# A change to a kernel

A Trainium2 kernel in raw Bass. Each change is traced through the code before it is run; then its result is given, and at the end why.

## The inputs

From the reference program:

~~~python
D_MODEL = 1024
BATCH = 1
SEQ = 1024
DEPTH = 2
CHUNK = 64
N_MIXERS = 2
EPS = 1e-6
SGU_BLOCK = 128
GMLP_HIDDEN = 2 * D_MODEL
SGU_GROUPS = 8
SGU_GROUP_DIM = GMLP_HIDDEN // SGU_GROUPS
N_HEADS = 16
HEAD_DIM = D_MODEL // N_HEADS
LEFT_CHUNKS = 8
BAND = (LEFT_CHUNKS + 1) * CHUNK
REL_MIN = -(CHUNK - 1)
REL_MAX = 128
N_REL = REL_MAX - REL_MIN + 1
D_FF = -(-(8 * D_MODEL) // (3 * 256)) * 256
N_A = (DEPTH + 1) // 2
N_B = DEPTH // 2
kernel_name = "hybrid_gmlp_chunkattn_trunk"
_drawn_inputs = setup_inputs
def setup_inputs(seed: int = 0) -> dict:
    key = jax.random.key(seed)
    ks = jax.random.split(key, 16)
    f32 = jnp.float32
    def nrm(k, shape, scale):
        return jax.random.normal(k, shape, f32) * scale
    return {
        "x": jax.random.normal(ks[0], (BATCH, SEQ, D_MODEL), f32),
        "norm_mix_g": 1.0 + nrm(ks[1], (DEPTH, D_MODEL), 0.05),
        "norm_ffn_g": 1.0 + nrm(ks[2], (DEPTH, D_MODEL), 0.05),
        "final_g": 1.0 + nrm(ks[3], (D_MODEL,), 0.05),
        "a_w_in": nrm(ks[4], (N_A, D_MODEL, 2 * GMLP_HIDDEN), D_MODEL ** -0.5),
        "a_v_gain": 1.0 + nrm(ks[5], (N_A, GMLP_HIDDEN), 0.05),
        "a_w_s": nrm(ks[6], (N_A, SGU_GROUPS, SGU_BLOCK, SGU_BLOCK), 0.5 * SGU_BLOCK ** -0.5),
        "a_b_s": 1.0 + nrm(ks[7], (N_A, SGU_GROUPS, SGU_BLOCK), 0.1),
        "a_w_out": nrm(ks[8], (N_A, GMLP_HIDDEN, D_MODEL), GMLP_HIDDEN ** -0.5),
        "b_w_qkv": nrm(ks[9], (N_B, D_MODEL, 3 * N_HEADS * HEAD_DIM), D_MODEL ** -0.5),
        "b_rel_bias": nrm(ks[10], (N_B, N_HEADS, N_REL), 0.5),
        "b_w_out": nrm(ks[11], (N_B, N_HEADS * HEAD_DIM, D_MODEL), (N_HEADS * HEAD_DIM) ** -0.5),
        "ffn_w_gate": nrm(ks[12], (DEPTH, D_MODEL, D_FF), D_MODEL ** -0.5),
        "ffn_w_up": nrm(ks[13], (DEPTH, D_MODEL, D_FF), D_MODEL ** -0.5),
        "ffn_w_down": nrm(ks[14], (DEPTH, D_FF, D_MODEL), D_FF ** -0.5),
    }
def setup_inputs(seed=0):
    import zlib
    import numpy as np
    out = dict(_drawn_inputs(seed))
    spreads = {}
    factors = {'a_v_gain': 4.039}
    for name, (base, spread) in spreads.items():
        noise = np.random.default_rng([zlib.crc32(name.encode()), seed]).standard_normal(out[name].shape)
        drawn = base * np.exp(spread * noise) if base else spread * noise
        out[name] = __import__('jax').numpy.asarray(drawn.astype(out[name].dtype))
    for name, factor in factors.items():
        out[name] = (out[name] * factor).astype(out[name].dtype)
    return out
~~~

## The kernel

This version passes the check below. Parts that the changes do not touch are left out, as marked.

~~~python
from contextlib import ExitStack
import concourse.bass as bass
from concourse import mybir
F32 = mybir.dt.float32
F32R = mybir.dt.float32r
ALU = mybir.AluOpType
ACT = mybir.ActivationFunctionType
P = 128
SEQ = 1024
D = 1024
KT = D // P
HALF = SEQ // 2
NH2 = SEQ // HALF
# ... lines 14 to 16 left out
GMLP = 2 * D
GROUPS = 8
GDIM = GMLP // GROUPS
# ... lines 20 to 24 left out
LEFT = 8 * CHUNK // P
WIN = (LEFT + 1) * P
N_REL = 192
SHIFT = P
# ... lines 29 to 45 left out
def ge(eng, sem, value):
    if isinstance(value, int) and value <= 0:
        return
    eng.wait_ge(sem, value)
# ... lines 50 to 54 left out
def trunk(nc, x_t, gains, v_gain, w_s_t, b_s, rel_rev, ident_d, w_units, out_t):
# ... lines 56 to 58 left out
    with ExitStack() as ctx:
        def sb(name, shape, dt=F32, at=ctx):
            return at.enter_context(nc.sbuf_tensor(name, shape, dt))
        def sem(name):
            return ctx.enter_context(nc.semaphore(name))
        bank = [ctx.enter_context(nc.psum_tensor(f"bank{i}", [P, 512], F32)) for i in range(4)]
        scores = ctx.enter_context(nc.psum_tensor("scores", [P, 1024], F32))
        probs_t = ctx.enter_context(nc.psum_tensor("probs_t", [P, 1024], F32))
# ... lines 67 to 74 left out
        with ExitStack() as n:
            acc = sb("acc", [P, HALF], F32, n)
            full = [sb(f"full{i}", [P, HALF], F32, n) for i in range(2)]
            rstd = [sb(f"rstd{h}", [P, HALF], F32, n) for h in range(NH2)]
        pt_hi, pt_lo = ([sb(f"pt_{name}0", [P, 2 * WIN // P, P], F32R)] for name in ("hi", "lo"))
        ones = sb("ones", [P, P])
        ident = sb("ident", [P, P])
        gain = sb("gain", [P, 5, KT])
        vgain = sb("vgain", [P, GMLP // P])
        eps = sb("eps", [P, 1])
# ... lines 85 to 100 stand in the diff
            ws_lo = sb("ws_lo", [P, P], F32R, a)
            bs = sb("bs", [P, P], F32, a)
        with ExitStack() as f:
            w_hi += [sb(f"w_hi{i}", [P, UNIT], F32R, f) for i in (4, 5)]
            w_lo += [sb(f"w_lo{i}", [P, UNIT], F32R, f) for i in (4, 5)]
            h_hi = sb("h_hi", [P, 2, SEQ], F32R, f)
            h_lo = sb("h_lo", [P, 2, SEQ], F32R, f)
        q2 = sb("q2", [P, 2, SEQ], F32R)
        k2_hi = sb("k2_hi", [P, 2, SEQ], F32R)
# ... lines 110 to 116 stand in the diff
        o_full = sb("o_full", [P, HALF])
        o_hi = sb("o_hi", [P, HALF], F32R)
        o_lo = sb("o_lo", [P, HALF], F32R)
        rel = v_raw[0][0:HEADS, :, :].rearrange("p t n -> p (t n)")[:, 0:N_REL]
        rel_pad = v_raw[1][0:HEADS, :, :].rearrange("p t n -> p (t n)")[:, 0:REV]
# ... lines 122 to 124 left out
        x_in = [[sem(f"x_in{h}_{k}") for k in range(KT)] for h in range(NH2)]
# ... lines 126 to 129 left out
        sq_done, acc_done, mean_done = sem("sq_done"), sem("acc_done"), sem("mean_done")
# ... lines 131 to 135 left out
        v_in = [sem(f"v_in{i}") for i in range(NH2)]
        ws_in, ws_masked, ws_hi_done, ws_lo_done = sem("ws_in"), sem("ws_masked"), sem("ws_hi_done"), sem("ws_lo_done")
        vs_hi, vs_lo = sem("vs_hi"), sem("vs_lo")
        mix_done = sem("mix_done")
        class Hidden:
            def __init__(self, name):
                self.mm = sem(name + "_mm")
# ... lines 143 to 148 left out
        hid = {"G": Hidden("g"), "F1": Hidden("f1"), "F2": Hidden("f2")}
        p_done, p_read = sem("p_done"), sem("p_read")
        p_hi = sem("p_hi")
        qk_done, biased, neg_done, exp_done = sem("qk_done"), sem("biased"), sem("neg_done"), sem("exp_done")
        inv_done, normed, t_done = sem("inv_done"), sem("normed"), sem("t_done")
        pt_hi_done, pt_lo_done, pv_done = sem("pt_hi_done"), sem("pt_lo_done"), sem("pv_done")
        o_hi_done, o_lo_done = sem("o_hi_done"), sem("o_lo_done")
        o_moved, o_added = sem("o_moved"), sem("o_added")
# ... lines 157 to 160 left out
        def r32(ap):
            return ap.bitcast(F32)
# ... lines 163 to 165 left out
        def x_final(eng, n, h, k):
# ... lines 167 to 169 left out
            elif before == "B":
                eng.wait_ge(p_read, p_number(PAIRS - 1, f"out{h}", k) + 1)
            else:
                its = GROUPS if before == "G" else CHUNKS
                eng.wait_ge(hid[before].added, 16 * (its - 1) + 8 * h + k + 1)
# ... lines 175 to 178 left out
        def mean_bank(n, h):
            return bank[4 + h] if NORMS[n] in ("load", "B") else bank[4 * h]
        def out_events(name, lo, hi):
            return [((name, n), n % 2) for n in range(lo, hi)]
        order = {-1: [(("q", 0), 2)]}
        for pair in range(PAIRS):
            order[pair] = [(("k", 0), 0), (("k", 1), 1), (("v", 0), 2), (("vt", 0), 1), (("v", 1), 0), (("vt", 1), 2)]
            if pair == 0:
                order[pair][:3] = [(("k", 0), 0), (("v", 0), 1), (("q first", 1), 2), (("k", 1), 1)]
# ... lines 188 to 194 stand in the diff
        number = {(pair, event): n for n, (pair, event, b) in enumerate(plan)}
        before = {(pair, event): max([m for m in range(n) if plan[m][2] == b], default=-1)
                  for n, (pair, event, b) in enumerate(plan)}
        bank_of = {(pair, event): bank[b] for pair, event, b in plan}
        P_BODY = len(order[1])
        def by_pair(table, it, event):
            if isinstance(it, int):
                return table[it, event]
            assert all(table[pair, event] == table[1, event] + (pair - 1) * P_BODY for pair in range(1, PAIRS - 1))
            return it * P_BODY + (table[1, event] - P_BODY)
        def p_number(it, what, i=0):
            return by_pair(number, it, (what, i))
        def p_bank(it, what, i=0):
# ... lines 208 to 215 stand in the diff
            return max(0, LEFT - step(s)[0]) * P
        def pt_tiles(pt, s):
            return pt[s // 2 % 2][:, s % 2 * (WIN // P) + window(s) // P:(s % 2 + 1) * (WIN // P), :]
        def flipped(ap):
            return ap.rearrange("p (t c) -> p t c", c=P)[:, :, ::-1]
        def tiled(ap):
            return ap.rearrange("p (t c) -> p t c", c=P)
        def rows_of(head):
            return slice(head * HD, (head + 1) * HD)
# ... lines 225 to 231 left out
        def _(sp):
# ... lines 233 to 242 left out
            sp.dma_start(ident[:, :], ident_d).then_inc(small_in, 16)
# ... lines 244 to 261 left out
            sp.wait_ge(y_out, 16 * NH2 * KT)
        @block.gpsimd
        def _(pool):
            def split(u, r, loads, slot):
                pool.wait_ge(raw_in[r], loads)
                pool.sem_inc(taken)
                pool.tensor_scalar(w_hi[slot][:, :], raw[r][:, :], 1.0, 1.0, ALU.mult, ALU.mult).then_inc(w_split, 1)
                pool.wait_ge(w_split, u * 2 + 1)
                pool.tensor_tensor(w_lo[slot][:, :], raw[r][:, :], r32(w_hi[slot][:, :]),
                                   ALU.subtract).then_inc(w_split, 1)
# ... lines 272 to 286 left out
            def used_g(it, s):
                if isinstance(it, int):
                    pool.wait_ge(v_done, CB * BLOCKS)
                elif s < 2:
                    pool.wait_ge(hid["G"].mm, it * 4 + (s - 1))
                else:
                    pool.wait_ge(hid["G"].down, it * 16)
            def used_f(name):
                def used(it, s):
                    if not isinstance(it, int):
                        if s < 4:
                            pool.wait_ge(hid[name].mm, it * 4 + (s // 2 - 1))
                        else:
                            pool.wait_ge(hid[name].down, it * 16)
                    elif name == "F1":
                        if s < 2:
                            pool.wait_ge(hid["G"].mm, 4 * GROUPS - 1 + s)
                        else:
                            pool.wait_ge(hid["G"].down, 16 * GROUPS)
                    else:
                        pool.wait_ge(p_done, p_number(PAIRS - 1, *[("out1p", 7), ("k", 1), ("v", 1), ("out1", 7)][min(s, 3)]) + 1)
                return used
            def used_b(it, s):
                if isinstance(it, int) and it == 0:
                    pool.wait_ge(hid["F1"].mm, 4 * CHUNKS - 1 + s // 2)
                elif isinstance(it, int):
                    last = [number[0, ("q first", 1)], number[0, ("k", 1)], number[0, ("v", 1)], number[0, ("q", 1)]][s]
                    pool.wait_ge(p_done, last + 1)
                else:
                    last = p_number(1, *[("out1p", 7), ("k", 1), ("v", 1), ("q", 1)][s])
                    pool.wait_ge(p_done, it * P_BODY + (last + 1 - 2 * P_BODY))
# ... lines 318 to 323 left out
            for h, tiles in ((0, range(KT)), (1, range(Y_DVE, KT))):
                pool.wait_ge(sq_done, 8 * (NH2 * 4 + h) + 8)
# ... lines 326 to 328 left out
                pool.wait_ge(rstd_done, 2 * (NH2 * 4 + h) + 2)
                for k in tiles:
                    scaled += 1
                    pool.wait_ge(y_gained, scaled)
                    pool.tensor_tensor(x[:, k, toks(h)], x[:, k, toks(h)], rstd[h][:, :], ALU.mult).then_inc(y_pool, 1)
        @block.tensor
        def _(pe):
            def product(out, lhs, rhs, start, stop, signal=None):
                (lh, ll), (rh, rl) = lhs, rhs
                pe.matmul(out, lh, rh, start=start, stop=False)
                pe.matmul(out, lh, rl, start=False, stop=False)
                last = pe.matmul(out, ll, rh, start=False, stop=stop)
                if signal is not None:
                    last.then_inc(signal, 1)
# ... lines 343 to 356 left out
            def mean(n, h):
                pe.wait_ge(acc_done, 7 * (NH2 * n + h) + 7)
# ... lines 359 to 417 left out
            def gmlp_event(it, h, f, s, hooks):
                def u(f):
                    pe.wait_ge(v_gelu, (CB - 1) * BLOCKS + 2 * f + 2)
                    project([bank[2 * f + 1][:, :]], f, it * 4 + (B_G + f), h, 0, None, hooks)
# ... lines 422 to 425 left out
                    u(0)
                    u(1)
                pe.wait_ge(vs_lo, it * 8 + (4 * h + 4))
# ... lines 429 to 435 stand in the diff
                    project([bank[2 * f][:, :], bank[2 * f + 1][:, :]], 2 * f, it * 6 + (u0 + 2 * f), h, norm, s.mm, hooks)
                return event
            def fill(it, what, i=0):
                ge(pe, p_read, by_pair(before, it, (what, i)) + 1)
                return p_bank(it, what, i)
            def part(it, what, h, k, unit, slot):
# ... lines 442 to 444 left out
                product(p_bank(it, what, h)[:, :], w(slot, k * P, (k + 1) * P), hn(k, toks(h)), k == 0, k == KT - 1,
                        p_done if k == KT - 1 else None)
# ... lines 447 to 451 left out
            def scores_of(it, s):
                i, head = step(s)
                if s == 0:
                    pe.wait_ge(p_read, p_number(it, "k", 1) + 1)
                    pe.wait_ge(k2_zero, 2)
                ge(pe, biased, it * 16 + s)
                off = window(s)
                tq = slice(i * P, (i + 1) * P)
                parts = ([(off, SPLIT)] if off < SPLIT else []) + [(max(off, SPLIT), WIN)]
                for at, to in parts:
                    tk = slice((i - LEFT) * P + at, (i - LEFT) * P + to)
                    out = scores[:, SHIFT + at:SHIFT + to]
                    pe.matmul(out, q2[:, head, tq], k2_hi[:, head, tk], start=True, stop=False)
                    mm = pe.matmul(out, q2[:, head, tq], k2_lo[:, head, tk], start=False, stop=True)
                mm.then_inc(qk_done, 1)
            def transpose_probs(it, s):
                i = step(s)[0]
# ... lines 469 to 475 stand in the diff
                pe.wait_ge(p_read, p_number(it, "vt", (i + 1) // 4) + 1)
                pe.wait_ge(pt_lo_done, it * 16 + (2 * c + 2))
                if c % 2 == 0:
                    ge(pe, o_added, it * 8 + c)
                both = [(key, 0, 2) for key in range(max(0, i - LEFT + 1), i + 1)]
                for key, q, n in both + ([(i - LEFT, 0, 1)] if i >= LEFT else []) + [(i + 1, 1, 1)]:
                    tiles = WIN // P
                    at = q * tiles + key - (i + q - LEFT)
                    cols = slice((2 * head + q) * P, (2 * head + q + n) * P)
                    out = bank[3][:, cols]
                    if n == 2:
                        out = tiled(out)
                    parts = [pt[c % 2][:, at:at + tiles:tiles - 1, :] if n == 2 else pt[c % 2][:, at, :]
                             for pt in (pt_hi, pt_lo)]
                    pe.matmul(out, v2[:, key, head, :], parts[0], start=head == 0 and key == both[0][0] and n == 2, stop=False)
                    mm = pe.matmul(out, v2[:, key, head, :], parts[1], start=False, stop=head == 1 and q == 1)
                    if q == 1:
                        mm.then_inc(pv_done, 1)
            def attention(it, first, last):
                u = it * 4 + B_B
                if first:
                    project([fill(-1, "q", 0)[:, :], fill(0, "k", 0)[:, :], fill(0, "v", 0)[:, :]], 0, u, 0, 2,
                            p_done, ((6, lambda: mean(2, 1)),), each=True)
                    project([fill(0, "q first", 1)[:, :], fill(0, "k", 1)[:, :]], 0, u, 1, 2, p_done, each=True)
                else:
                    for what, slot in (("k", 1), ("v", 2)):
# ... lines 502 to 512 stand in the diff
                        h = m // 2
                        pe.wait_ge(p_read, p_number(it, "v", h) + 1)
                        out = fill(it, "vt", h)
                        for t in range(4):
                            tr = pe.transpose(out[:, t * P:(t + 1) * P], atmp[h][:, t * P:(t + 1) * P], ident[:, :])
                        tr.then_inc(p_done, 1)
# ... lines 519 to 526 stand in the diff
                        if n == 0:
                            pe.wait_ge(w_split, (u + (3 if last else 4)) * 2 + 2)
                            pe.wait_ge(o_lo_done, it * 2 + 1)
                        out_product(it, "out0", n, 3 if last else 0)
                if not last:
# ... lines 532 to 551 left out
            pe.wait_ge(p_read, p_number(PAIRS - 1, "out0", 7) + 1)
            def ffn2(it, first, last):
                def hook():
                    mean(3, 1)
                def banks_free():
                    pe.wait_ge(p_read, p_number(PAIRS - 1, "out1", 7) + 1)
# ... lines 558 to 562 left out
        def _(act):
            def square(n, h, k):
                x_final(act, n, h, k)
                halves = NH2 * n + h
                if k == 0:
                    ge(act, mean_done, halves)
                    dst = sums(n, h)
                else:
                    ge(act, acc_done, 7 * halves + max(0, k - (1 if (n, h) == (3, 0) else 2)))
                    dst = square_buffer(n, h, k)
                act.activation(dst[:, :], x[:, k, toks(h)], ACT.Square).then_inc(sq_done, 1)
            def std(n, h):
                act.wait_ge(mean_done, NH2 * n + h + 1)
                act.activation(rstd[h][:, :], mean_bank(n, h)[:, :], ACT.Sqrt, bias=eps[:, 0:1]).then_inc(std_done, 1)
# ... lines 577 to 579 left out
            def hi_tiles(n, h, lo=0, hi=KT):
                for k in range(lo, hi if n < 4 else 0):
                    act.wait_ge(hn_full, 16 * n + 8 * h + k + 1)
                    act.activation(hn_hi[:, k, toks(h)], full[k % 2][:, :], ACT.Copy).then_inc(hn_hi_done, 1)
# ... lines 584 to 594 left out
            def v_block(it, first, last):
                for t in range(BLOCKS):
# ... lines 597 to 601 left out
                    act.activation(vst[r][:, :], bank[t][:, :], ACT.Gelu_apprx_tanh).then_inc(v_gelu, 1)
# ... lines 603 to 606 left out
            def load_v(g, h):
                cols = slice(g * GDIM, (g + 1) * GDIM) if isinstance(g, int) else bass.ds(g * GDIM, GDIM)
                act.dma_start(v_raw[h][:, :, :], v_scratch[4 * h:4 * h + 4, :, cols].rearrange("t p n -> p t n")
                              ).then_inc(v_in[h], 16)
# ... lines 611 to 615 left out
                    b_src = b_s[bass.ds(g, 1), :]
                act.dma_start(ws_raw[:, :], w_src).then_inc(ws_in, 16)
                act.dma_start(bs[:, :], b_src.broadcast_to([P, P])).then_inc(ws_in, 16)
            def hi_of_event(s, it, j, dst):
# ... lines 620 to 650 stand in the diff
                def one(it, first, last):
                    s = hid[name]
                    def event(j):
                        f = j % 2
                        act.wait_ge(s.mm, it * 4 + (j + 1))
                        act.activation(atmp[f][:, :], bank[2 * f][:, :], ACT.Silu).then_inc(s.act, 1)
                        hi_of_event(s, it, j, h_hi)
                    for j in range(4):
                        if last and j == 3:
                            last_half(n, lambda: event(3))
# ... lines 661 to 668 left out
            def p_hi_part(it, what, i, dst, src=None, scale=1.0):
                act.wait_ge(p_done, p_number(it, what, i) + 1)
                act.activation(dst, src if src is not None else p_bank(it, what, i)[:, :], ACT.Copy,
                               scale=scale).then_inc(p_hi, 1)
            def attention(it, first, last):
                def query_hi(it, h, name="q"):
                    act.wait_ge(p_done, p_number(it, name, h) + 1)
# ... lines 676 to 679 left out
                def key_hi(h):
                    act.wait_ge(p_done, p_number(it, "k", h) + 1)
# ... lines 682 to 686 left out
                def o_move(tiles):
                    act.wait_ge(pv_done, it * 8 + (2 * tiles + 2))
                    ge(act, o_added, it * 8 + 2 * tiles)
                    for head in range(2):
                        act.activation(o_side[rows_of(head), :], bank[3][rows_of(1 - head), head * 2 * P:(head + 1) * 2 * P],
                                       ACT.Copy).then_inc(o_moved, 1)
                if first:
                    load_bias(0)
                    query_hi(-1, 0)
                    key_hi(0)
                    hi_tiles(2, 1)
                    query_hi(0, 1, "q first")
# ... lines 699 to 737 stand in the diff
                    squares(3, 0, 7)
                    std(3, 0)
                    hi_tiles(3, 0)
# ... lines 741 to 743 left out
            for h in range(NH2):
# ... lines 745 to 750 left out
            act.activation(rv[:, :], ssq[:, :], ACT.Sqrt, bias=eps[:, 0:1], scale=1.0 / GMLP).then_inc(rv_std, 1)
            for r in range(4):
                act.wait_ge(v_out[r], 2 * CB * 16)
            act.wait_ge(rel_out, 16)
            for h in range(NH2):
# ... lines 756 to 761 stand in the diff
            repeat(act, CHUNKS, ffn("F2", 4))
        @block.vector
        def _(dve):
            def add_squares(n, h, k):
                base = 7 * (NH2 * n + h)
                dve.wait_ge(sq_done, 8 * (NH2 * n + h) + k + 1)
                ge(dve, acc_done, base + k - 1)
                dve.tensor_tensor(sums(n, h)[:, :], sums(n, h)[:, :], square_buffer(n, h, k)[:, :],
                                  ALU.add).then_inc(acc_done, 1)
            def inverse(n, h, between=lambda: None):
                dve.wait_ge(std_done, NH2 * n + h + 1)
# ... lines 773 to 777 left out
                dve.wait_ge(rstd_done, 2 * (NH2 * n + h) + 2)
            def tile_full(n, h, k):
# ... lines 780 to 782 left out
                dve.scalar_tensor_tensor(full[k % 2][:, :], x[:, k, toks(h)], gain[:, n, k:k + 1], rstd[h][:, :],
                                         ALU.mult, ALU.mult).then_inc(hn_full, 1)
            def tile_lo(n, h, k):
                dve.wait_ge(hn_hi_done, 16 * n + 8 * h + k + 1)
                dve.tensor_tensor(hn_lo[:, k, toks(h)], full[k % 2][:, :], r32(hn_hi[:, k, toks(h)]),
                                  ALU.subtract).then_inc(hn_done, 1)
            def tiles(n, h):
# ... lines 790 to 830 left out
            def v_block(it, first, last):
                for t in range(BLOCKS):
# ... lines 833 to 836 left out
                    dve.tensor_tensor_reduce(mixed[:, :], vst[t % 4][:, :], vst[t % 4][:, :], 1.0, 0.0, ALU.mult,
                                             ALU.add, ssq_part[:, t:t + 1]).then_inc(v_ssq, 1)
                dve.wait_ge(v_ssq, it * 8 + 8)
                dve.tensor_tensor(ssq[:, :], ssq[:, :], ssq_part[:, :], ALU.add).then_inc(v_sum, 1)
            def split_product(s, it, j, lo, hi_part, in1, up):
                h, f = divmod(j, 2)
                ge(dve, s.lo, it * 4 + (j - 1))
                dve.tensor_tensor(full[f][:, :], up, in1, ALU.mult).then_inc(s.full, 1)
                dve.wait_ge(s.hi, it * 4 + (j + 1))
                dve.tensor_tensor(lo[:, f, toks(h)], full[f][:, :], r32(hi_part[:, f, toks(h)]),
                                  ALU.subtract).then_inc(s.lo, 1)
            def adds(s, it):
                def add(h, n):
                    d = 8 * h + n
                    dve.wait_ge(s.down, it * 16 + (d + 1))
                    dve.tensor_tensor(x[:, n, toks(h)], bank[4 + d % 4][:, :], x[:, n, toks(h)],
                                      ALU.add).then_inc(s.added, 1)
                return add
            def all_adds(s, it):
                add = adds(s, it)
# ... lines 857 to 862 stand in the diff
                dve.memset(ws_raw[CHUNK:P, 0:CHUNK], 0.0).then_inc(ws_masked, 1)
# ... lines 864 to 875 stand in the diff
                    dve.scalar_tensor_tensor(tiled(mixed[:, :]), tiled(bank[2 * f][:, :]), g_col,
                                             bs[:, None, :].broadcast_to([P, 4, P]), ALU.mult, ALU.add).then_inc(mix_done, 1)
# ... lines 878 to 890 stand in the diff
                    def event(j):
                        f = j % 2
                        dve.wait_ge(s.act, it * 4 + (j + 1))
                        split_product(s, it, j, h_lo, h_hi, atmp[f][:, :], bank[2 * f + 1][:, :])
                    for j in range(3):
                        event(j)
                        if first and j == 0:
                            dve.wait_ge(s.lo, 1)
                            tiles(n - 1, 1)
                            dve.wait_ge(hn_done, 16 * n)
                    if last:
                        last_half(s, it, n, adds(s, it), lambda: event(3))
                        if n == 4:
                            for k in range(Y_DVE):
                                dve.scalar_tensor_tensor(x[:, k, toks(1)], x[:, k, toks(1)], gain[:, 4, k:k + 1],
                                                         rstd[1][:, :], ALU.mult, ALU.mult).then_inc(y_full, 1)
# ... lines 907 to 910 left out
            def p_lo_part(it, what, i, number, dst, hi_part, src=None):
                src = src if src is not None else p_bank(it, what, i)[:, :]
                dve.wait_ge(p_hi, it * 6 + (2 + number))
                dve.tensor_tensor(dst, src, hi_part, ALU.subtract).then_inc(p_read, 1)
# ... lines 915 to 921 left out
            def mask_bias(it):
                dve.wait_ge(bias_in, (it + 1) * 16)
                dve.memset(bias[CHUNK:P, :, WIN - CHUNK:WIN], MASKED).then_inc(bias_masked, 1)
                dve.memset(bias[0:CHUNK, :, 0:CHUNK], MASKED).then_inc(bias_masked, 1)
            def attention(it, first, last):
                def out_add(name, h, n):
                    dve.wait_ge(p_done, p_number(it, name, n) + 1)
                    dve.tensor_tensor(x[:, n, toks(h)], p_bank(it, name, n)[:, :], x[:, n, toks(h)],
                                      ALU.add).then_inc(p_read, 1)
                def v_copy(h):
                    dve.wait_ge(p_done, p_number(it, "v", h) + 1)
# ... lines 933 to 940 left out
                def o_add(tiles):
                    ge(dve, o_hi_done, it * 2 + tiles // 2)
                    dve.wait_ge(o_moved, it * 8 + (2 * tiles + 2))
                    for head in range(2):
                        rows = rows_of(head)
                        dve.tensor_tensor(o_full[rows, tiles % 2 * 2 * P:(tiles % 2 + 1) * 2 * P],
                                          bank[3][rows, head * 2 * P:(head + 1) * 2 * P], o_side[rows, :],
                                          ALU.add).then_inc(o_added, 1)
                if first:
# ... lines 950 to 952 left out
                    tiles(2, 1)
                    query_lo(0, 1, "q first", 3)
                    keys_lo(1, 2)
                    for head in range(2):
                        dve.memset(r32(k2_lo[rows_of(1 - head), head, :]), 0.0).then_inc(k2_zero, 1)
                    mask_bias(0)
                else:
# ... lines 960 to 991 stand in the diff
                                  by_head(p_bank(it, "vt", h)))
                    if m == 2:
                        v_copy(1)
                    if m == 14 and not last:
# ... lines 996 to 1005 stand in the diff
                        out_add("out0", 0, n)
                if not last:
                    mask_bias(it + 1)
                    query_lo(it, 1)
                    return
                for k in (6, 7):
                    add_squares(3, 0, k)
# ... lines 1013 to 1035 left out
            for h in range(NH2):
                if h == 1:
                    sum_squares(0, 1)
                inverse(0, h)
                tiles(0, h)
            repeat(dve, CB, v_block)
# ... lines 1042 to 1047 stand in the diff
            repeat(dve, CHUNKS, ffn("F2", 4))
def kernel(x, norm_mix_g, norm_ffn_g, final_g, a_w_in, a_v_gain, a_w_s, a_b_s, a_w_out, b_w_qkv, b_rel_bias,
           b_w_out, ffn_w_gate, ffn_w_up, ffn_w_down):
    import numpy as np
# ... lines 1052 to 1080 left out
    for pair in range(PAIRS):
# ... lines 1082 to 1104 left out
~~~

## The check

Each version is built for the chip and then run in the instruction-level simulator with its race detector on. The run must end, and the outputs must be finite and agree with the reference within bounds. A version can fail by a data race, a semaphore race, a deadlock, NaN or inf, wrong values, a read of memory that it has not written, or a refusal by the build. The simulator fills memory that was never written with NaN and refuses most reads of bytes that still belong to an earlier tile.

## Change 1, to the kernel above

~~~diff
--- before.py
+++ after.py
@@ -85,16 +85,16 @@
         ssq = sb("ssq", [P, BLOCKS])
         ssq_part = sb("ssq_part", [P, BLOCKS])
         rv = sb("rv", [P, BLOCKS])
-        rowmax = sb("rowmax", [P, 2])
-        negmax = sb("negmax", [P, 2])
-        rowsum = sb("rowsum", [P, 2])
-        rowinv = sb("rowinv", [P, 2])
+        rowmax = sb("rowmax", [P, 3])
+        negmax = sb("negmax", [P, 3])
+        rowsum = sb("rowsum", [P, 3])
+        rowinv = sb("rowinv", [P, 3])
         with ExitStack() as a:
             y_hi = sb("y_hi", [P, 2, SEQ], F32R, a)
             y_lo = sb("y_lo", [P, 2, SEQ], F32R, a)
             v_raw = [sb(f"v_raw{i}", [P, 4, GDIM], F32, a) for i in range(NH2)]
-            v_hi = sb("v_hi", [P, 4, GDIM], F32R, a)
-            v_lo = sb("v_lo", [P, 4, GDIM], F32R, a)
+            v_hi = [sb(f"v_hi{i}", [P, 4, GDIM], F32R, a) for i in range(NH2)]
+            v_lo = [sb(f"v_lo{i}", [P, 4, GDIM], F32R, a) for i in range(NH2)]
             mixed = sb("mixed", [P, HALF], F32, a)
             ws_raw = sb("ws_raw", [P, P], F32, a)
             ws_hi = sb("ws_hi", [P, P], F32R, a)
@@ -110,7 +110,7 @@
         k2_lo = sb("k2_lo", [P, 2, SEQ], F32R)
         v2 = sb("v2", [P, BLOCKS, 2, P], F32R)
         bias = sb("bias", [P, 2, WIN])
-        prob = [sb(f"prob{i}", [P, WIN]) for i in range(2)]
+        prob = [sb(f"prob{i}", [P, WIN]) for i in range(3)]
         pt_hi += [sb("pt_hi1", [P, 2 * WIN // P, P], F32R)]
         pt_lo += [sb("pt_lo1", [P, 2 * WIN // P, P], F32R)]
         o_side = sb("o_side", [P, 2 * P])
@@ -188,7 +188,7 @@
             if pair:
                 order[pair] += out_events("out1p", 0, KT)
             if pair < PAIRS - 1:
-                order[pair] += out_events("out0", 0, 3) + [(("q", 0), 2)] + out_events("out0", 3, KT) + [(("q", 1), 2)]
+                order[pair] += out_events("out0", 0, 2) + [(("q", 0), 2)] + out_events("out0", 2, KT) + [(("q", 1), 2)]
             else:
                 order[pair] += out_events("out0", 0, KT) + [(("out1", n), 2 + n % 2) for n in range(KT)]
         plan = [(pair, event, b) for pair in order for event, b in order[pair]]
@@ -208,8 +208,10 @@
             return bank_of[it if isinstance(it, int) else 1, (what, i)]
         V_1 = {0: (0, 1, 2), 1: (3, 4, 5, 6), 2: (7,)}
         OUT1P = {3: (0, 1), 4: (2,), 5: (3, 4), 6: (5,), 7: (6, 7)}
-        OUT0 = {11: (0,), 12: (1,), 13: (2,), 14: (3,), 15: (4,), 16: (5,), 17: (6,), 18: (7,)}
-        NEXT_Q = [{8: (0,), 9: (1, 2), 11: (3, 4), 13: (5, 6), 14: (7,)}, {16: (0,), 17: (1, 2, 3), 18: (4, 5)}]
+        OUT0 = {12: (0,), 13: (1,), 14: (2,), 15: (3,), 16: (4,), 17: (5,), 18: (6,), 19: (7,)}
+        NEXT_Q = [{8: (0,), 9: (1, 2), 11: (3, 4), 13: (5, 6), 14: (7,)}, {16: (0,), 17: (1, 2), 18: (3, 4), 19: (5,)}]
+        LAG = 3
+        STEPS = 16 + LAG + 1
         def step(s):
             return 2 * (s // 4) + s % 2, s % 4 // 2
         def window(s):
@@ -429,7 +431,7 @@
                 pe.wait_ge(ws_lo_done, it + 1)
                 ch = slice(f * P, (f + 1) * P)
                 for t in range(4):
-                    product(bank[2 * f][:, t * P:(t + 1) * P], (v_hi[:, t, ch], v_lo[:, t, ch]),
+                    product(bank[2 * f][:, t * P:(t + 1) * P], (v_hi[h][:, t, ch], v_lo[h][:, t, ch]),
                             (ws_hi[:, :], ws_lo[:, :]), True, True, s.mm if t == 3 else None)
             def ffn_event(u0, norm):
                 def event(it, h, f, s, hooks):
@@ -469,7 +471,7 @@
                 pe.wait_ge(normed, it * 16 + (s + 1))
                 ge(pe, pt_lo_done, it * 16 + s)
                 for j in range(max(0, LEFT - i), LEFT + 1):
-                    t = pe.transpose(probs_t[:, j * P:(j + 1) * P], prob[s % 2][:, j * P:(j + 1) * P], ident[:, :])
+                    t = pe.transpose(probs_t[:, j * P:(j + 1) * P], prob[s % 3][:, j * P:(j + 1) * P], ident[:, :])
                 t.then_inc(t_done, 1)
             def values(it, c):
                 i, head = step(2 * c)
@@ -502,11 +504,11 @@
                         for h in range(NH2 if what == "k" else 1):
                             for k in range(KT):
                                 part(it, what, h, k, u + slot, slot)
-                for m in range(19):
-                    if 0 <= m - 2 < 16:
-                        transpose_probs(it, m - 2)
+                for m in range(STEPS):
                     if m < 16:
                         scores_of(it, m)
+                    if 0 <= m - LAG < 16:
+                        transpose_probs(it, m - LAG)
                     for k in V_1.get(m, ()):
                         part(it, "v", 1, k, u + 2, 2)
                     if m in (1, 3):
@@ -519,8 +521,8 @@
                     for h in range(NH2 if not last else 0):
                         for k in NEXT_Q[h].get(m, ()):
                             part(it, "q", h, k, u + 3, 3)
-                    if m >= 4 and m % 2 == 0:
-                        values(it, m // 2 - 2)
+                    if m >= 5 and m % 2 == 1:
+                        values(it, (m - 5) // 2)
                     for n in OUT1P.get(m, ()) if not first else ():
                         out_product(it, "out1p", n, 0)
                     for n in OUT0.get(m, ()):
@@ -620,31 +622,34 @@
                 act.wait_ge(s.full, it * 4 + (j + 1))
                 h, f = divmod(j, 2)
                 act.activation(dst[:, f, toks(h)], full[f][:, :], ACT.Copy).then_inc(s.hi, 1)
+            def v_his(it, h):
+                act.wait_ge(v_in[h], (it + 1) * 16)
+                ge(act, hid["G"].mm, it * 4 + (2 * h - 2))
+                for t in range(4):
+                    act.activation(v_hi[h][:, t, :], v_raw[h][:, t, :], ACT.Copy,
+                                   scale=rv[:, 4 * h + t:4 * h + t + 1]).then_inc(vs_hi, 1)
             def gmlp(it, first, last):
                 s = hid["G"]
+                if not last:
+                    for h in range(NH2):
+                        act.wait_ge(vs_lo, it * 8 + (4 * h + 4))
+                        load_v(it + 1, h)
                 act.wait_ge(ws_masked, it + 1)
                 ge(act, s.mm, it * 4)
                 act.activation(ws_hi[:, :], ws_raw[:, :], ACT.Copy).then_inc(ws_hi_done, 1)
                 def event(j):
-                    h, f = divmod(j, 2)
-                    if f == 0:
-                        act.wait_ge(v_in[h], (it + 1) * 16)
-                        ge(act, s.mm, it * 4 + 2 * h)
-                        for t in range(4):
-                            act.activation(v_hi[:, t, :], v_raw[h][:, t, :], ACT.Copy,
-                                           scale=rv[:, 4 * h + t:4 * h + t + 1]).then_inc(vs_hi, 1)
+                    f = j % 2
                     act.wait_ge(s.mm, it * 4 + (j + 1))
                     act.activation(atmp[f][:, :], bank[2 * f + 1][:, :], ACT.Gelu_apprx_tanh).then_inc(s.act, 1)
                     hi_of_event(s, it, j, y_hi)
+                    if f == 1 and not last:
+                        v_his(it + 1, j // 2)
                 for j in range(3):
                     event(j)
                 if last:
                     last_half(1, lambda: event(3))
                     return
                 event(3)
-                act.wait_ge(vs_lo, (it + 1) * 8)
-                for h in range(NH2):
-                    load_v(it + 1, h)
                 act.wait_ge(ws_lo_done, it + 1)
                 load_ws(it + 1)
             def ffn(name, n):
@@ -699,39 +704,40 @@
                 else:
                     key_hi(0)
                 key_hi(1)
-                for m in range(19):
-                    if 0 <= m - 2 < 16:
-                        s = m - 2
+                for m in range(STEPS):
+                    if 0 <= m - 1 < 16:
+                        s = m - 1
+                        c = slice(s % 3, s % 3 + 1)
+                        act.wait_ge(inv_done, it * 16 + (s + 1))
+                        act.activation(prob[s % 3][:, window(s):], prob[s % 3][:, window(s):], ACT.Copy,
+                                       scale=rowinv[:, c]).then_inc(normed, 1)
+                    if m < 16:
+                        off = window(m)
+                        c = slice(m % 3, m % 3 + 1)
+                        act.wait_ge(neg_done, it * 16 + (m + 1))
+                        act.activation(prob[m % 3][:, off:], prob[m % 3][:, off:], ACT.Exp, bias=negmax[:, c],
+                                       accum_out=rowsum[:, c]).then_inc(exp_done, 1)
+                    if 0 <= m - LAG < 16:
+                        s = m - LAG
                         act.wait_ge(t_done, it * 16 + (s + 1))
                         ge(act, pv_done, it * 8 + (s // 2 - 1))
                         act.activation(pt_tiles(pt_hi, s), tiled(probs_t[:, window(s):WIN]), ACT.Copy
                                        ).then_inc(pt_hi_done, 1)
-                    if 0 <= m - 1 < 16:
-                        s = m - 1
-                        act.wait_ge(inv_done, it * 16 + (s + 1))
-                        act.activation(prob[s % 2][:, window(s):], prob[s % 2][:, window(s):], ACT.Copy,
-                                       scale=rowinv[:, s % 2:s % 2 + 1]).then_inc(normed, 1)
-                    if m < 16:
-                        off = window(m)
-                        act.wait_ge(neg_done, it * 16 + (m + 1))
-                        act.activation(prob[m % 2][:, off:], prob[m % 2][:, off:], ACT.Exp,
-                                       bias=negmax[:, m % 2:m % 2 + 1],
-                                       accum_out=rowsum[:, m % 2:m % 2 + 1]).then_inc(exp_done, 1)
                     if m in (1, 3):
                         p_hi_part(it, "vt", m // 2, v2_part(m // 2, False), by_head(p_bank(it, "vt", m // 2)))
                     if m == 15 and not last:
                         load_bias(it + 1)
-                    if m in (6, 10, 14, 18):
-                        o_move((m - 6) // 4)
-                    if m in (10, 18):
-                        act.wait_ge(o_added, it * 8 + (4 if m == 10 else 8))
-                        if m == 18 or not first:
-                            act.wait_ge(p_done, p_number(it, "out0" if m == 18 else "out1p", 7) + 1)
+                    if m in (7, 11, 15, 19):
+                        o_move((m - 7) // 4)
+                    if m in (11, 19):
+                        act.wait_ge(o_added, it * 8 + (4 if m == 11 else 8))
+                        if m == 19 or not first:
+                            act.wait_ge(p_done, p_number(it, "out0" if m == 19 else "out1p", 7) + 1)
                         act.activation(flipped(o_hi[:, :]), tiled(o_full[:, :]), ACT.Copy).then_inc(o_hi_done, 1)
                     if m == 14 and not last:
                         query_hi(it, 0)
-                    if m >= 12 and last:
-                        square(3, 0, m - 12)
+                    if m >= 13 and last:
+                        square(3, 0, m - 13)
                 if not last:
                     query_hi(it, 1)
                 else:
@@ -756,6 +762,8 @@
                 load_v(0, h)
             load_ws(0)
             act.wait_ge(rv_done, 1)
+            for h in range(NH2):
+                v_his(0, h)
             repeat(act, GROUPS, gmlp)
             repeat(act, CHUNKS, ffn("F1", 2))
             repeat(act, PAIRS, attention)
@@ -857,6 +865,11 @@
                 for h in range(NH2):
                     for k in range(KT):
                         add(h, k)
+            def v_los(it, h, tiles):
+                for t in tiles:
+                    dve.wait_ge(vs_hi, it * 8 + (4 * h + t + 1))
+                    dve.scalar_tensor_tensor(v_lo[h][:, t, :], v_raw[h][:, t, :], rv[:, 4 * h + t:4 * h + t + 1],
+                                             r32(v_hi[h][:, t, :]), ALU.mult, ALU.subtract).then_inc(vs_lo, 1)
             def gmlp(it, first, last):
                 s = hid["G"]
                 dve.wait_ge(ws_in, (it + 1) * 32)
@@ -864,12 +877,7 @@
                 dve.wait_ge(ws_hi_done, it + 1)
                 dve.tensor_tensor(ws_lo[:, :], ws_raw[:, :], r32(ws_hi[:, :]), ALU.subtract).then_inc(ws_lo_done, 1)
                 def event(j):
-                    h, f = divmod(j, 2)
-                    if f == 0:
-                        for t in range(4):
-                            dve.wait_ge(vs_hi, it * 8 + (4 * h + t + 1))
-                            dve.scalar_tensor_tensor(v_lo[:, t, :], v_raw[h][:, t, :], rv[:, 4 * h + t:4 * h + t + 1],
-                                                     r32(v_hi[:, t, :]), ALU.mult, ALU.subtract).then_inc(vs_lo, 1)
+                    f = j % 2
                     dve.wait_ge(s.mm, it * 4 + (j + 1))
                     ge(dve, s.full, it * 4 + j)
                     g_col = vgain[:, 2 * it + f:2 * it + f + 1] if isinstance(it, int) else vgain[:, bass.ds(it * 2 + f, 1)]
@@ -878,13 +886,21 @@
                     dve.wait_ge(mix_done, it * 4 + (j + 1))
                     dve.wait_ge(s.act, it * 4 + (j + 1))
                     split_product(s, it, j, y_lo, y_hi, atmp[f][:, :], mixed[:, :])
-                for j in range(3):
-                    event(j)
+                event(0)
+                event(1)
+                if not last:
+                    v_los(it + 1, 0, range(4))
+                event(2)
                 if last:
                     last_half(s, it, 1, adds(s, it), lambda: event(3))
-                else:
-                    event(3)
-                    all_adds(s, it)
+                    return
+                event(3)
+                add = adds(s, it)
+                for h in range(NH2):
+                    for k in range(KT):
+                        add(h, k)
+                        if k % 4 == 3:
+                            v_los(it + 1, 1, [2 * h + k // 4])
             def ffn(name, n):
                 def one(it, first, last):
                     s = hid[name]
@@ -960,32 +976,32 @@
                     for h in range(NH2):
                         keys_lo(h, 1 + h)
                     v_copy(0)
-                for m in range(19):
+                for m in range(STEPS):
                     if 0 <= m - 1 < 16:
                         s = m - 1
-                        c = slice(s % 2, s % 2 + 1)
+                        c = slice(s % 3, s % 3 + 1)
                         dve.wait_ge(exp_done, it * 16 + (s + 1))
                         dve.reciprocal(rowinv[:, c], rowsum[:, c]).then_inc(inv_done, 1)
-                    if 0 <= m - 2 < 16:
-                        s = m - 2
-                        dve.wait_ge(pt_hi_done, it * 16 + (s + 1))
-                        dve.tensor_tensor(pt_tiles(pt_lo, s), tiled(probs_t[:, window(s):WIN]),
-                                          r32(pt_tiles(pt_hi, s)), ALU.subtract).then_inc(pt_lo_done, 1)
                     if m < 16:
                         off = window(m)
-                        c = slice(m % 2, m % 2 + 1)
+                        c = slice(m % 3, m % 3 + 1)
                         dve.wait_ge(qk_done, it * 16 + (m + 1))
                         if m == 0:
                             dve.wait_ge(bias_masked, it * 2 + 2)
-                        ge(dve, t_done, it * 16 + (m - 1))
+                        ge(dve, t_done, it * 16 + (m - 2))
                         dve.sem_inc(step_begun)
-                        dve.tensor_tensor_reduce(prob[m % 2][:, off:], scores[:, SHIFT + off:SHIFT + WIN],
+                        dve.tensor_tensor_reduce(prob[m % 3][:, off:], scores[:, SHIFT + off:SHIFT + WIN],
                                                  bias[:, step(m)[1], off:], 1.0, -3.0e38, ALU.add, ALU.max,
                                                  rowmax[:, c]).then_inc(biased, 1)
                         dve.wait_ge(biased, it * 16 + (m + 1))
                         dve.tensor_scalar(negmax[:, c], rowmax[:, c], -1.0, None, ALU.mult).then_inc(neg_done, 1)
-                    if m >= 14 and last:
-                        add_squares(3, 0, m - 13)
+                    if 0 <= m - LAG < 16:
+                        s = m - LAG
+                        dve.wait_ge(pt_hi_done, it * 16 + (s + 1))
+                        dve.tensor_tensor(pt_tiles(pt_lo, s), tiled(probs_t[:, window(s):WIN]),
+                                          r32(pt_tiles(pt_hi, s)), ALU.subtract).then_inc(pt_lo_done, 1)
+                    if m >= 15 and last:
+                        add_squares(3, 0, m - 14)
                     if m in (2, 3):
                         h = m - 2
                         p_lo_part(it, "vt", h, 3 + h, v2_part(h, True), r32(v2_part(h, False)),
@@ -996,10 +1012,10 @@
                         query_lo(it, 0)
                     for n in OUT1P.get(m, ()) if not first else ():
                         out_add("out1p", 1, n)
-                    if m in (6, 10, 14, 18):
-                        o_add((m - 6) // 4)
-                    if m in (10, 18):
-                        dve.wait_ge(o_hi_done, it * 2 + (1 if m == 10 else 2))
+                    if m in (7, 11, 15, 19):
+                        o_add((m - 7) // 4)
+                    if m in (11, 19):
+                        dve.wait_ge(o_hi_done, it * 2 + (1 if m == 11 else 2))
                         dve.tensor_tensor(flipped(o_lo[:, :]), tiled(o_full[:, :]), flipped(r32(o_hi[:, :])),
                                           ALU.subtract).then_inc(o_lo_done, 1)
                     for n in OUT0.get(m, ()):
@@ -1042,6 +1058,8 @@
             dve.wait_ge(rv_std, 1)
             dve.reciprocal(rv[:, :], rv[:, :]).then_inc(rv_done, 1)
             dve.wait_ge(rv_done, 1)
+            for h in range(NH2):
+                v_los(0, h, range(4))
             repeat(dve, GROUPS, gmlp)
             repeat(dve, CHUNKS, ffn("F1", 2))
             repeat(dve, PAIRS, attention)
~~~

### Trace

1. The hunks in order.
 - rowmax, negmax, rowsum and rowinv widen to 3 columns; v_hi and v_lo become two buffers each (+8 KiB in scope `a`).
 - prob becomes three buffers (+2560 B).
 - The plan moves ("q",0) before out0 2.
 - OUT0 and NEXT_Q shift; LAG=3, STEPS=20.
 - PE mixes from v_hi[h] and v_lo[h]; transposes read prob[s%3] three steps later; values move to odd m.
 - ACT: `v_his` runs one group ahead, load_v moves to the head of gmlp, and the attention steps are reordered.
 - DVE: `v_los` runs ahead and attention is reordered.
 - Both engines get a prologue for group 0.

2. Space. Scope `a` is y 16 KiB, v_raw 8, v_hi 8, v_lo 8, mixed 2 and ws/bs 2: about 44 KiB. It is released before q2 is placed. The later group q2, k2_hi, k2_lo, v2 (32), bias (5), prob (7.5), pt_hi1 and pt_lo1 (10), and o_* (7) is about 61.5 KiB, so it sets the peak. Growth is about 2.5 KiB. The whole total cannot be formed.

3. Do shifted overlays meet live data? bias and prob now lie over v_lo[0], v_lo[1], mixed and ws. Those are last used in group 7, and F1 lies between. F1's h_lo lies over v_hi[0] and v_hi[1]; it is written after F1's own mm signal. The Trainium skill's TensorE page states that MATMULs start and complete in program order, so the mixes that read v_hi are finished.

4. v_hi reuse. `ge(act, hid["G"].mm, it * 4 + (2 * h - 2))`, called with g. Group 0 gives -2 and 0, both skipped. Group 1: h=0 needs 2, h=1 needs 4. Events 0,1 of group 0 read half 0 and bring mm to 2; events 2,3 bring it to 4. Group 7, h=1: 28, which is all of group 6. Exact.

5. v_lo reuse. `v_los(it + 1, 0, range(4))` follows event(1), which waited for mm it*4+2. Half 1 follows event(3), mm it*4+4. Tile list `2 * h + k // 4` gives 0,1,2,3, so vs_lo climbs in order. vs_hi for group 1, h=1, t=3 is 8+4+3+1=16, the prologue's 8 plus eight more from ACT. Equal.

6. v_raw reload. The load of group it+1 waits for vs_lo it*8+4h+4. That increment follows the DVE read, which itself waited on vs_hi, so ACT's read is finished too. v_in reaches (g+1)*16 with one load outstanding per half. The largest load, from it=6, is group 7. The last trip skips loads, v_his and v_los alike.

7. Can the new head wait in ACT close a cycle? In group 1 it wants vs_lo 16, whose last increment follows add(1,7) of group 0. That needs down 16, which needs y_hi and y_lo of event 3; ACT issued its part and load_ws before reaching the head. v_los half 1 needs v_his after event(3), which needs v_in from the load at group 0's head, satisfied by the DVE prologue. No cycle.

8. Removed coupling: vs_lo of half 1 used to follow DVE's events 0 and 1, and so also held PE off bank[2f]. Now it arrives a group earlier. What guards bank[2f] at h=1? Directly before the mix products the printed event has only vs_lo and ws_lo_done. `ffn_event` prints no wait either, although it overwrites bank[2f] and bank[2f+1] per event, so a passing FFN must be guarded in the common driver, in omitted lines 343-417. For G, a wait there on full or lo follows mix_done in DVE's code. Lines 422-425 are omitted too. This is inference, not proof; it stays the chief doubt.

9. Plan order. PE finishes q0 tile 7 at m=14, before OUT0[14]=2, with out0 0 at 12 and out0 1 at 13: sequence 0,1,q0,2, as planned. DVE runs query_lo at m=14 before out_add of 2. NEXT_Q[1] covers 0..5 by m=19 as the older table did by m=18, so the omitted tail still has 6,7. q1 starts at m=16, after q0's read at 14. Counts agree.

10. prob slots. DVE m writes prob[m%3] after `ge(dve, t_done, it * 16 + (m - 2))`: m=3 needs 1, transpose 0; m=15 needs 13, transpose 12, the slot's previous user. Across pairs, m=0 asks it*16-2 and m=1 asks it*16-1; slot 0 last held s=15 and slot 1 s=13. Is s=15's transpose finished by m=0? DVE's pt_lo for s=15 already waited for pt_hi, hence t_done 16(it). Closed. The statistics columns follow the same chain: exp and normed of s-3 precede its transpose.

11. Cycle test at step m. PE: scores(m) needs biased m, from DVE m-1. transpose(m-3) needs normed m-2, from ACT m-2, and pt_lo_done m-3, from DVE m-1. DVE m needs exp_done m, ACT m-1, and t_done m-2, PE m. ACT m: normed(m-1) needs DVE's reciprocal of m; exp(m) needs neg m; pt_hi(m-3) needs the transpose. DVE then does pt_lo(m-3). No loop for m=3, 9 or 15; m=16..19 drains.

12. Values. values(c) at m=2c+5 needs pt_lo_done 2c+2, DVE m=2c+4. A pt slot rewritten for s=2c waits for pv_done c-1, and values(c-2) ran at m=2c+1. o_move(t) at m=4t+7 needs values(2t+1), PE m=4t+7; values(2), m=9, needs o_add(0), m=7. PE, ACT and DVE accesses to bank[3] are serialised by pv_done, o_moved and o_added, which the skill's bank-collision rule requires.

13. o_hi at m=11 waits for out1p 7 (PE m=7); at m=19 for out0 7, issued at PE m=19 after values(7), its bank's former user out0 5 read at m=17. out0 0 at m=12 needs o_lo from m=11.

14. Last pair. Squares k=0..6 at m=13..19, remainder from 7; add_squares k=1..5 at 15..19, then 6,7. Square k waits for out0 k, added at m=k+12. Square 6 wants five adds; DVE does the fifth at m=19 before o_add(3), needing square 5 from m=18. Closes. The buffers of sums(3,0) are in omitted lines.

15. Forecast: no printed line yields a failure. The riskiest new access is PE's half-1 mix into bank[2f] without the old vs_lo coupling, closed only through the shared driver guard that the FFN also needs. Among printed accesses, the early v_lo[0] write is closed by `dve.wait_ge(s.mm, it * 4 + (j + 1))`. A pass is expected, with a bank race as the alternative.

Verdict before the run: it passes the check (chance of passing: 84 in 100).

### Result

The version passed the check. It also gave the right result on a Trainium2 chip.

## Why change 1 passed

A near version failed with a data race:

~~~text
RaceCondition: Single-core race (core 0)
WRITE(atmp1) without proper synchronization with prior op READ(atmp1) which is DVE instruction #1754, but this WRITE is only synchronized with DVE instructions through #1753.
Prior Instruction I-9575 : DVE TensorTensor wait:S[acc_done]>=47 out=[dt.float32@atmp0_set:[[512, 128], [1, 512]]] in=[dt.float32@atmp0_set:[[512, 128], [1, 512]], dt.float32@atmp1_set:[[512, 128], [1, 512]]] op=AluOpType.add  update:S[acc_done]++1
Current Instruction I-7556 : ACT Activation wait:S[acc_done]>=48 out=[dt.float32@atmp1_set:[[512, 128], [1, 512]]] in=[dt.float32@x_set+7168:[[8192, 128], [1, 512]], 0, 1, 0] func=ActivationFunctionType.Square  update:S[sq_done]++1
~~~

From that version to this one:

~~~diff
--- before.py
+++ after.py
@@ -737,6 +737,6 @@
                     if m == 14 and not last:
                         query_hi(it, 0)
-                    if m >= 12 and last:
-                        square(3, 0, m - 12)
+                    if m >= 13 and last:
+                        square(3, 0, m - 13)
                 if not last:
                     query_hi(it, 1)
@@ -1001,6 +1001,6 @@
                         dve.tensor_tensor(pt_tiles(pt_lo, s), tiled(probs_t[:, window(s):WIN]),
                                           r32(pt_tiles(pt_hi, s)), ALU.subtract).then_inc(pt_lo_done, 1)
-                    if m >= 14 and last:
-                        add_squares(3, 0, m - 13)
+                    if m >= 15 and last:
+                        add_squares(3, 0, m - 14)
                     if m in (2, 3):
                         h = m - 2
~~~

The change lengthens the attention loop from 19 to `STEPS` = 20 trips, while the last pair's sum of squares is finished after the loop by fixed code: `squares(3, 0, 7)` on ACT and `for k in (6, 7):` on DVE. The version keeps the join with `square(3, 0, m - 13)` at m = 13..19, squares 0..6, and `add_squares(3, 0, m - 14)` at m = 15..19, adds 1..5. Each add occurs once.

The near version kept `m - 12` and `m - 13`. With 20 trips the loop then issues squares 0..7 and adds 1..6, and the tail issues square 7 and add 6 again. By the code, for half 0 of this norm and k from 1 to 7, add k waits for 42 + k - 1 and square k for 42 + k - 1. Both copies of add 6 wait for 47, and the first raises `acc_done` to 48. That meets square 7's wait while the second copy may still read atmp1. The message shows this: ACT waits for 48 at x_set+7168 (tile 7), and the DVE read waits for 47.

The read is likely the second copy. It directly follows `out_add("out0", 0, n)` for n = 7, whose `p_read` increment square 7 also awaits, which fits #1753 and #1754. The rule is the code's count: one `acc_done` increment for each of tiles 1 to 7, seven per half.

The trace in hindsight. The forecast was right. Step 14 decided the place that the near version gets wrong: "Squares k=0..6 at m=13..19" and "add_squares k=1..5 at 15..19, then 6,7" recount correctly, and square 6's wait of 47 is five adds above 42. 

Left-out lines carried step 8 (the guard on bank[2f], inferred from the FFN), step 9 (the tail that issues q tiles 6 and 7), step 14 (the buffers of `sums` and `square_buffer`) and, without saying so, step 3 (the size of `UNIT`). The pass settles the doubt of step 8 for the simulator, and the space total left open in step 2 for the build. The chip run gave the right result too, though it does not show which line guards the bank.

To carry over. When a software-pipelined loop gains a trip, list the indices that every m-offset call emits on each engine and join them to the fixed tail after the loop. A repeated index adds a read that the old count does not cover, so a later wait can pass on the first copy's increment while the repeated read is still outstanding.
